# A change to a kernel

A Trainium2 kernel in Tile. Each change is traced through the code before it is run; then its result is given, and at the end why.

## The inputs

From the reference program:

~~~python
D_MODEL = 1024
BATCH = 1
SEQ = 1024
DEPTH = 1
DEC_BATCH = 8
DEC_SEQ = 1
PAST_LEN = 2048
PAGE_SIZE = 128
HEAD_DIM = 64
HEADS_PER_GROUP = 4
GROUPS = ((128, 1), (512, 4), (2048, 16))
N_GROUPS = len(GROUPS)
N_HEADS = HEADS_PER_GROUP * N_GROUPS
ATTN_WIDTH = N_HEADS * HEAD_DIM
ATTN_OUT_WIDTH = HEADS_PER_GROUP * HEAD_DIM
ROT_DIM = HEAD_DIM // 4
ROPE_THETA = 500000.0
C_CONV = D_MODEL
CONV_WIDTH = 31
D_FF = 2816
FFN_CONV_WIDTH = 3
EPS = 1e-6
NEG = -1e30
IN_WIDTH = 2 * C_CONV + 3 * ATTN_WIDTH + 2 * D_MODEL
SPLITS = (C_CONV, 2 * C_CONV, 2 * C_CONV + ATTN_WIDTH, 2 * C_CONV + 2 * ATTN_WIDTH,
          2 * C_CONV + 3 * ATTN_WIDTH, 2 * C_CONV + 3 * ATTN_WIDTH + D_MODEL)
kernel_name = 'hybrid_conformer_conv_dilated_swa_convffn_step'
_drawn_inputs = setup_inputs
def setup_inputs(seed: int = 0) -> dict:
    key = jax.random.key(seed)
    ks = iter(jax.random.split(key, 32))
    def nrm(shape, scale):
        return scale * jax.random.normal(next(ks), shape, jnp.float32)
    L = DEPTH
    w0, w1, w2 = GROUPS[0][0], GROUPS[1][0], GROUPS[2][0]
    kvs = lambda w: (L, DEC_BATCH, min(w, PAST_LEN), HEADS_PER_GROUP, HEAD_DIM)
    return {
        'x_prompt': nrm((BATCH, SEQ, D_MODEL), 1.0),
        'x_sample': nrm((DEC_BATCH, DEC_SEQ, D_MODEL), 1.0),
        'state_conv': nrm((L, DEC_BATCH, CONV_WIDTH - 1, C_CONV), 0.5),
        'cache_k_w128': nrm(kvs(w0), 1.0),
        'cache_v_w128': nrm(kvs(w0), 1.0),
        'cache_k_w512': nrm(kvs(w1), 1.0),
        'cache_v_w512': nrm(kvs(w1), 1.0),
        'cache_k_w2048': nrm(kvs(w2), 1.0),
        'cache_v_w2048': nrm(kvs(w2), 1.0),
        'state_ffn_conv': nrm((L, DEC_BATCH, FFN_CONV_WIDTH - 1, 2 * D_FF), 1.0),
        'g_mix': 1.0 + nrm((L, D_MODEL), 0.05),
        'w_in': nrm((L, D_MODEL, IN_WIDTH), D_MODEL ** -0.5),
        'w_dw': nrm((L, CONV_WIDTH, C_CONV), CONV_WIDTH ** -0.5),
        'b_dw': nrm((L, C_CONV), 0.02),
        'ln_g': 1.0 + nrm((L, C_CONV), 0.05),
        'ln_b': nrm((L, C_CONV), 0.02),
        'w_conv_out': nrm((L, C_CONV, D_MODEL), C_CONV ** -0.5),
        'w_attn_out': nrm((L, ATTN_OUT_WIDTH, D_MODEL), ATTN_OUT_WIDTH ** -0.5),
        'w_out': nrm((L, D_MODEL, D_MODEL), D_MODEL ** -0.5),
        'g_ffn': 1.0 + nrm((L, D_MODEL), 0.05),
        'w_up': nrm((L, D_MODEL, 2 * D_FF), D_MODEL ** -0.5),
        'w_fdw': nrm((L, FFN_CONV_WIDTH, 2 * D_FF), FFN_CONV_WIDTH ** -0.5),
        'b_fdw': nrm((L, 2 * D_FF), 0.02),
        'w_down': nrm((L, D_FF, D_MODEL), D_FF ** -0.5),
        'g_final': 1.0 + nrm((D_MODEL,), 0.05),
    }
def setup_inputs(seed=0):
    import zlib
    import numpy as np
    out = dict(_drawn_inputs(seed))
    spreads = {}
    factors = {'b_dw': 4.141, 'ln_g': 2.758, 'ln_b': 8.0, 'b_fdw': 4.031}
    for name, (base, spread) in spreads.items():
        noise = np.random.default_rng([zlib.crc32(name.encode()), seed]).standard_normal(out[name].shape)
        drawn = base * np.exp(spread * noise) if base else spread * noise
        out[name] = __import__('jax').numpy.asarray(drawn.astype(out[name].dtype))
    for name, factor in factors.items():
        out[name] = (out[name] * factor).astype(out[name].dtype)
    return out
~~~

## The kernel

This version passes the check below. Parts that the changes do not touch are left out, as marked.

~~~python
from collections import deque
from contextlib import ExitStack
import numpy as np
import concourse.bass as bass
import concourse.tile as tile
from concourse import mybir
from concourse._compat import with_exitstack
F32 = mybir.dt.float32
F32R = mybir.dt.float32r
AF = mybir.ActivationFunctionType
ALU = mybir.AluOpType
AX = mybir.AxisListType
P = 128
DM = 1024
SEQ = 1024
NS = 8
T = SEQ + NS
NC3 = 3
CW = T // NC3
KB = DM // P
DFF = 2816
NPAIR = DFF // P
EPS = 1e-6
NEG = -1e30
DILS = (1, 4, 16)
WINS = (128, 512, 2048)
SLOT = 1056
NSLOT = 32
WB = 3
PSA = {"mm": 4, "s": 1, "t": 1, "o": 1}
PSB = {"mm": 6, "s": 1, "t": 1}
ZB = 4
EARLY = 300
GAPS = (4, 3, 2)
LAG = 1
PACE = 3
POOLK = (0, 1, 2, 3)
TURNS = ((0, 0, 0, 1, 1, 1), (2, 2, 2, 2, 2, 3))
RATES = (2.6, 2)
R5 = 2.5
RA = (2.5, 2.5, 3, 3)
OMAJOR = 2
B_RATE = 1
FIN = ((0, 440), (440, 776), (776, T))
HALF = 64
OW = 2 * HALF + 4
CHUNKS = ((0, 2), (2, 6), (6, 12), (12, 18), (18, 22))
HT = T // 2
SUB = HT // 2
PLAIN = 2
class Queue:
    def __init__(self, engine, tie):
        self.engine, self.tie, self.held, self.last = engine, tie, False, None
    def __getattr__(self, name):
        op = getattr(self.engine, name)
        def issue(*args, **kwargs):
            ins = op(*args, **kwargs)
            if self.held:
                self.tie(self.last, ins)
                self.last = ins
            return ins
        return issue
@with_exitstack
def trunk_step(ctx: ExitStack, tc: tile.TileContext, A: dict):
    nc = tc.nc
    PS = bass.MemoryType.PSUM
    DR = bass.MemoryType.DRAM
    const = ctx.enter_context(tc.tile_pool(name="const", bufs=1))
    wp = ctx.enter_context(tc.tile_pool(name="wp", bufs=2))
    blk = ctx.enter_context(tc.tile_pool(name="blk", bufs=NSLOT))
    small = ctx.enter_context(tc.tile_pool(name="small", bufs=2))
    dram = ctx.enter_context(tc.tile_pool(name="dram", bufs=1, space=DR))
    psb = [tc.alloc_tile_pool(name="psa", bufs=1, space=PS)]
    ph = [tc.alloc_tile_pool(name="ph0", bufs=2)]
    def scratch(name, tag, w=4 * P):
        return ph[0].tile([P, w], F32, tag=tag, name=name)
    def slot(name, dt=F32, w=T):
        return blk.tile([P, SLOT], dt, tag="blk", name=name)[:, :w]
    psn = [PSA]
    def bank(name, tag="mm"):
        return psb[0].tile([P, 512], F32, tag=tag, name=name, bufs=psn[0][tag])
    def two_banks(name):
        return psb[0].tile([P, 2, 512], F32, tag="s", name=name, bufs=1)
    def wide(name):
        return psb[0].tile([P, NC3, 512], F32, tag="wide", name=name, bufs=2)
    def half_wide(name):
        return psb[0].tile([P, 512], F32, tag="wide", name=name, bufs=2)
    def v3(ap):
        return ap.rearrange("p (a b) -> p a b", a=NC3)
    later, second, third, taps = deque(), deque(), deque(), deque()
    def advance(queue):
        while queue:
            if callable(queue[0]):
                queue.popleft()()
                return
            try:
                next(queue[0])
                return
            except StopIteration:
                queue.popleft()
    def pump():
        advance(later)
        for _ in range(B_RATE):
            advance(second)
        advance(third)
        rate[1] += rate[0]
        while rate[1] >= 1:
            advance(taps)
            rate[1] -= 1
    rate = [0, 0]
    def drain():
        while later or second or third or taps:
            pump()
    def cs(c):
        return slice(c * CW, (c + 1) * CW)
    def load_const(name, shape):
        t = const.tile(list(shape), F32, name=f"c_{name}")
        nc.sync.dma_start(t, A[name])
        return t
# ... lines 120 to 122 left out
    anchor, last_tap = [None], [None]
    def after(first, then):
        if first is not None:
            tc.add_manual_dep(
                then.ins, first.ins.name,
                mybir.DependencyInfo(mybir.DependencyClass.NoSync, mybir.DependencyReason.DATA),
                reason="order",
            )
    def ready(first, then):
        tc.add_manual_dep(
            then.ins, first.ins.name,
            mybir.DependencyInfo(mybir.DependencyClass.Sync, mybir.DependencyReason.DATA),
            reason="together",
        )
    act, dve = Queue(nc.scalar, after), Queue(nc.vector, after)
    def hold(on):
        act.held = dve.held = on
        act.last = dve.last = None
    def fetch_w(src, name):
        n = src.shape[-1]
        raw = wp.tile([P, 1024], F32, tag="raw", name=f"raw_{name}")[:, :n]
        return raw, nc.sync.dma_start(raw, src)
    def w_tiles(name):
        return [wp.tile([P, 1024], F32R, tag=n, name=f"{n}_{name}", bufs=WB) for n in ("hi", "lo")]
    def split_w(raw, name, extra=False):
        if extra:
            hi, lo = (slot(f"{n}_{name}", F32R, 1024) for n in ("hi", "lo"))
        else:
            hi, lo = (t[:, :raw.shape[-1]] for t in w_tiles(name))
        with tc.high_priority(EARLY):
            act.activation(hi, raw, AF.Copy)
            dve.tensor_tensor(out=lo, in0=raw, in1=hi.bitcast(F32), op=ALU.subtract)
        return hi, lo
    def load_by_dma(src, name):
        raw, d = fetch_w(src, name)
        hi, lo = w_tiles(name)
        with tc.high_priority(EARLY):
            act.activation(hi, raw, AF.Copy)
            act.activation(lo, raw, AF.Copy, scale=-1.0)
            nc.gpsimd.dma_start(lo, src, accum_op=ALU.add)
        paced(d)
        return hi, lo
    def load_w(src, name, extra=False):
        raw, d = fetch_w(src, name)
        w = split_w(raw, name, extra)
        paced(d)
        return w
    def paced(d):
        n_weights[0] += 1
        if n_weights[0] % pace[0] == 0 and cache_jobs:
            dst, s = cache_jobs.pop(0)
            after(d, nc.sync.dma_start(dst, s))
    def product(ps, w, off, xh, xl, c, ks=None, late=False, behind=None):
        n = len(xh)
        sl = cs(c) if isinstance(c, int) else c
# ... lines 178 to 188 left out
    def mm_blocks(jobs, xh, xl):
        for c in range(NC3):
            for w, off, name, evac in jobs:
                ps = bank(f"{name}_{c}")
                product(ps, w, off, xh, xl, c)
                evac(c, ps[:, :CW])
                pump()
    def mm_wide(jobs, xh, xl, order):
        tiles = [wide(name) for _, _, name, _ in jobs]
        for j, c in order:
            w, off, _, evac = jobs[j]
            product(tiles[j][:, c, :], w, off, xh, xl, c)
            if c == NC3 - 1:
                evac(tiles[j][:, :, :CW])
    ONE = ((0, 0), (0, 1), (0, 2))
    def split(src, hi, lo):
        act.activation(hi, src, AF.Copy)
        dve.tensor_tensor(out=lo, in0=src, in1=hi.bitcast(F32), op=ALU.subtract)
    mean_col = const.tile([P, 1], F32, name="mean_col")
    nc.vector.memset(mean_col, 1.0 / DM)
    eps_col = const.tile([P, 1], F32, name="eps_col")
    nc.vector.memset(eps_col, EPS)
    onesm = const.tile([P, P], F32, name="onesm")
    nc.vector.memset(onesm, 1.0)
    TOFF = (0, 128, 216)
    ALL = (0, 1, 2)
    def offsets(n):
        return [*range(0, n - P + 1, P)] + [n - P] * (n % P > 0)
    def token_mean(s_tile, starts, name):
        ps = bank(f"tm_{name}", "t")
        for j, o in enumerate(starts):
            nc.tensor.matmul(ps[:, j:j + 1], s_tile[:, o:o + P], mean_col, start=True, stop=True)
        return ps[:, :len(starts)]
    def group_starts(*groups):
        return [c * CW + off for c in groups for off in TOFF]
    def rsqrt(ps, tmp):
        y, r, u = tmp
        act.activation(y, ps, AF.Sqrt, bias=eps_col)
        dve.reciprocal(r, y)
        dve.scalar_tensor_tensor(u, r, -0.5, r, ALU.mult, ALU.mult)
        dve.scalar_tensor_tensor(y, ps, EPS, u, ALU.add, ALU.mult)
        dve.scalar_tensor_tensor(r, y, 1.5, r, ALU.add, ALU.mult)
        return r
    def token_rstd(ps, name):
        t = small.tile([P, 3, 9], F32, tag="rs", name=f"rs_{name}")
        return rsqrt(ps, [t[:, i, :ps.shape[-1]] for i in range(3)])
    def spread(r, name, behind=None, n=CW, d=None, tag="s"):
        offs = offsets(n)
        m = len(offs)
        d = (scratch(f"diag_{name}", "sm", m * P) if d is None else d).rearrange("p (a b) -> p a b", a=m)
        dve.tensor_tensor(
            out=d,
            in0=ident.unsqueeze(1).broadcast_to([P, m, P]),
            in1=r.unsqueeze(2).broadcast_to([P, m, P]),
            op=ALU.mult,
        )
        ps = bank(f"sp_{name}", tag)
        for j, off in enumerate(offs):
            after(behind, nc.tensor.matmul(ps[:, off:off + P], onesm, d[:, j, :], start=True, stop=True))
        return ps[:, :n]
    def add_square(s, x, sl, first, name):
        n = sl.stop - sl.start
        if first:
            nc.scalar.activation(s[:, sl], x[:, sl], AF.Square)
            return
        if n == CW:
            q = scratch(f"sq_{name}", "pr", CW)
        else:
            q = scratch(f"sq_{name}", "ca", T)
        nc.scalar.activation(q, x[:, sl], AF.Square)
        nc.vector.tensor_tensor(out=s[:, sl], in0=s[:, sl], in1=q, op=ALU.add)
    def rms_rows(blocks, c, rps, gi, outs_h, outs_l, name, ks=range(KB)):
        ts = {}
        for i, k in enumerate((*ks, None)):
            if k is not None:
                ts[k] = scratch(f"nrm_{name}{k}{c}", "pk", CW)
                dve.scalar_tensor_tensor(ts[k], blocks[k][:, cs(c)], pv[:, gi, k:k + 1], rps, ALU.mult, ALU.mult)
            if i:
                split(ts[ks[i - 1]], outs_h[ks[i - 1]][:, cs(c)], outs_l[ks[i - 1]][:, cs(c)])
# ... lines 268 to 270 left out
    def load_x(c, ks=range(KB)):
        for k in ks:
            nc.sync.dma_start(xs[k][:, cs(c)], x_in[k][:, cs(c)])
    pv = load_const("pvec", [P, 7, KB])
    warm = const.tile([P, 1], F32, name="warm")
    nc.scalar.activation(warm, mean_col, AF.Sqrt)
    G_MIX, G_FFN, G_FIN, B_DW, LN_G, LN_B = range(6)
# ... lines 278 to 280 left out
    def load_rows(c):
        for off in TOFF:
            name = f"xrow{c}{off}"
            x_rows.append(scratch(name, "cu", T)[:, :DM] if len(x_rows) in (4, 5) else slot(name, F32, DM))
            nc.sync.dma_start(x_rows[-1], A["x_rows"][c * CW + off:c * CW + off + P])
    def load_first(o, name):
        first_w.append(fetch_w(w_in[o], name)[0])
    raw0 = scratch("raw_ag0", "ca", T)[:, :1024]
    PARTS = (slice(0, 2 * P), slice(2 * P, KB * P))
    nc.sync.dma_start(raw0[:, PARTS[0]], w_in[8][:, PARTS[0]])
    load_x(0, (0,))
    nc.sync.dma_start(raw0[:, PARTS[1]], w_in[8][:, PARTS[1]])
    load_x(0, range(1, KB))
    ident = load_const("ident", [P, P])
# ... lines 295 to 299 left out
    x_sum = small.tile([P, 9], F32, tag="mu", name="x_sum")
    def scaled_split(c, ks=range(KB), g=G_MIX):
        for k in ks:
            xk = xs[k][:, cs(c)]
            act.activation(hh[k][:, cs(c)], xk, AF.Copy, scale=pv[:, g, k:k + 1])
            dve.scalar_tensor_tensor(hl[k][:, cs(c)], xk, pv[:, g, k:k + 1], hh[k][:, cs(c)].bitcast(F32),
                                     ALU.mult, ALU.subtract)
# ... lines 307 to 309 left out
    def first_products(blocks, c):
        for i in blocks:
            pss[c, i] = bank(f"first{i}{c}")
            end[c] = product(pss[c, i], ws[i], 0, hh, hl, c, late=c == i == 0)
    def first_rows(c):
        for i in range(3 * c, 3 * c + 3):
            sq = scratch(f"sq_n1{i}", "ca", T)
            act.activation(sq[:, :DM], x_rows[i], AF.Square, scale=DM ** -0.5, accum_out=x_sum[:, i:i + 1])
        ps = spread(token_rstd(x_sum[:, 3 * c:3 * c + 3], f"n1{c}"), f"n1{c}", end[c])
        return lambda: act.activation(rows1[:, cs(c)], ps, AF.Copy)
    def first_evac(blocks, c):
        for i in blocks:
            dve.tensor_tensor(out=first_out[i][:, cs(c)], in0=pss[c, i][:, :CW], in1=rows1[:, cs(c)], op=ALU.mult)
    def rescale(c):
        rms_rows(xs, c, rows1[:, cs(c)], G_MIX, hh, hl, "n1")
    R1, R2 = (0, 1, 2), (3, 4)
    hold(True)
    hi0 = wp.tile([P, 1024], F32R, tag="hi", name="hi_ag0", bufs=WB)
    lo0 = wp.tile([P, 1024], F32R, tag="lo", name="lo_ag0", bufs=WB)
# ... lines 329 to 356 left out
    anchor[0] = dve.tensor_tensor(out=first_out[1], in0=first_out[1], in1=first_out[0], op=ALU.mult)
# ... lines 358 to 369 left out
    hsum = const.tile([P, KB, NS], F32, name="hsum")
    def history():
        for i in range(2):
            t = slot(f"hist{i}", F32, 960).rearrange("p (k b t) -> p k b t", k=4, b=NS)
            nc.sync.dma_start(t, A["conv_hist"][:, i * 960:(i + 1) * 960].rearrange("p (k b t) -> p k b t", k=4, b=NS))
            yield
            for k in range(4):
                nc.vector.tensor_tensor(out=t[:, k], in0=t[:, k],
                                        in1=wdw[:, 4 * i + k, 0:30].unsqueeze(1).broadcast_to([P, NS, 30]), op=ALU.mult)
                if k % 2:
                    yield
            nc.vector.tensor_reduce(out=hsum[:, 4 * i:4 * i + 4, :], in_=t, op=ALU.add, axis=AX.X)
            yield
    def rows_copy(dst, src, b0, b1, lead, part=(0, 1)):
        s = src[b0:b1, lead:].rearrange("b (p f) -> p b f", p=P)
        d = dst[b0:b1].rearrange("b (p f) -> p b f", p=P)
        n = s.shape[-1] // part[1]
        f = slice(part[0] * n, (part[0] + 1) * n)
        return d[:, :, f], s[:, :, f]
# ... lines 389 to 396 left out
    u_dram = [dram.tile([P, T], F32, name=f"u_dram{k}") for k in range(KB)]
    c_sum = scratch("c_sum", "ln", T)
    c_dram = [dram.tile([P, T], F32, name=f"c_dram{k}") for k in range(KB)]
    def in_jobs(*jobs, load=load_by_dma):
        mm_blocks([(load(w_in[o], name), 0, name, ev) for o, name, ev in jobs], hh, hl)
    def glu(j, sg=None, u=None):
        sg = sg or slot(f"sg{j}")
        u = u or slot(f"u{j}")
        def ev_gate(c, ps):
            nc.scalar.activation(sg[:, cs(c)], ps, AF.Sigmoid)
        def ev_lin(c, ps):
            anchor[0] = nc.vector.tensor_tensor(out=u[:, cs(c)], in0=ps, in1=sg[:, cs(c)], op=ALU.mult)
        def store():
            nc.gpsimd.dma_start(u_dram[j], u)
            nc.gpsimd.dma_start(A["o_u"][j], u[:, SEQ - 30:T])
        return ev_gate, ev_lin, store
    def conv_wide(j):
        w = wdw[:, j, :]
        u = scratch(f"cu{j}", "cu", T)
        nc.gpsimd.dma_start(u, u_dram[j])
        acc = scratch(f"ca{j}", "ca", T)
        nc.gpsimd.tensor_scalar(acc[:, :SEQ], u[:, :SEQ], w[:, 30:31], pv[:, B_DW, j:j + 1], ALU.mult, ALU.add)
        yield
        for d in range(1, 31):
            tap = nc.vector.scalar_tensor_tensor(
                acc[:, d:SEQ], u[:, :SEQ - d], w[:, 30 - d:31 - d], acc[:, d:SEQ], ALU.mult, ALU.add)
            after(anchor[0], tap)
            yield
        r = small.tile([P, NS], F32, tag="hr", name=f"hr{j}")
        last_tap[0] = tap
        after(tap, nc.vector.scalar_tensor_tensor(r, u[:, SEQ:T], w[:, 30:31], hsum[:, j, :], ALU.mult, ALU.add))
        nc.vector.tensor_scalar(acc[:, SEQ:T], r, pv[:, B_DW, j:j + 1], None, ALU.add)
        if j == 0:
            nc.scalar.activation(c_sum, acc, AF.Copy)
        else:
            nc.vector.tensor_tensor(out=c_sum, in0=c_sum, in1=acc, op=ALU.add)
        nc.gpsimd.dma_start(c_dram[j], acc)
    glus = [glu(0, *first_out[:2]), glu(1, *first_out[2:4]), glu(2, first_out[4])]
    for j in range(KB):
        if j > 2:
            glus.append(glu(j))
            in_jobs((8 + j, f"ag{j}", glus[j][0]))
        if j > 1:
            in_jobs((j, f"al{j}", glus[j][1]))
        if j == 0:
            taps.append(history())
            rate[0] = RATES[0]
        glus[j][2]()
        taps.append(conv_wide(j))
        if j == 2:
            rope_c, rope_s = slot("rope_c"), slot("rope_s")
            nc.sync.dma_start(rope_c, A["rope"][0])
            nc.sync.dma_start(rope_s, A["rope"][1])
    def perm(ap, g):
        return ap[:, :SEQ].rearrange("p (m r) -> p r m", r=DILS[g])
    def major(ap, g):
        return ap[:, :SEQ].rearrange("p (r m) -> p r m", r=DILS[g])
    def rope(t, g, name):
        p = slot(f"{name}p")
        nc.vector.stream_shuffle(p, t, [i ^ 8 for i in range(32)])
        nc.vector.tensor_tensor(out=t, in0=t, in1=rope_c, op=ALU.mult)
        nc.vector.tensor_tensor(out=p, in0=p, in1=rope_s, op=ALU.mult)
        if g == 0:
            nc.vector.tensor_tensor(out=t, in0=t, in1=p, op=ALU.add)
            return t
        r = slot(f"{name}r")
        nc.vector.tensor_tensor(out=major(r, g), in0=perm(t, g), in1=perm(p, g), op=ALU.add)
        nc.vector.tensor_tensor(out=r[:, SEQ:T], in0=t[:, SEQ:T], in1=p[:, SEQ:T], op=ALU.add)
        return r
    def copy_to(t, scale):
        def ev(c, ps):
            nc.scalar.activation(t[:, cs(c)], ps, AF.Copy, scale=scale)
        return ev
    o_dram = [[dram.tile([SEQ, OW], F32, name=f"o_dram{g}{p}") for p in range(2)] for g in range(3)]
    ss_dram = [dram.tile([2 * NS, 3, P + 1], F32, name=f"ss_dram{p}") for p in range(2)]
    pp_dram = [dram.tile([2, 3, NS, P + 1], F32, name=f"pp_dram{p}") for p in range(2)]
    v_own = const.tile([P, 6, NS], F32, name="v_own")
    def write_kv(t, g, p, kv):
        if g == 0:
            nc.gpsimd.dma_start(A[f"o_{kv}p128"][p], t[:, SEQ - P:SEQ])
        elif g == 1:
            nc.gpsimd.dma_start(A[f"o_{kv}p512"][p], t[:, :SEQ].rearrange("p (r m) -> p r m", r=4)[:, :, P:])
        else:
            nc.gpsimd.dma_start(A[f"o_{kv}p2048"][p], t[:, :SEQ])
        nc.gpsimd.dma_start(A[f"o_{kv}new"][2 * g + p], t[:, SEQ:T])
    def attention_unit(g, p):
# ... lines 483 to 490 left out
        if g:
# ... lines 492 to 494 left out
            vt = vr
        nc.vector.tensor_copy(v_own[:, b, :], vt[:, SEQ:T])
        write_kv(vt, g, p, "v")
        v = slot(f"vk{b}", F32, SEQ).rearrange("p (i c) -> p i c", c=P)
        ot = slot(f"ot{b}", F32, 8 * OW).rearrange("p (i c) -> p i c", c=OW)
        def values():
            ps = two_banks(f"vtr{b}")
            for i in range(8):
                nc.tensor.transpose(ps[:, i // 4, i % 4 * P:(i % 4 + 1) * P], vt[:, i * P:(i + 1) * P], ident)
            nc.scalar.activation(v, ps.rearrange("p h (i c) -> p (h i) c", c=P), AF.Copy)
        def keys(i):
            prev = (g == 0 and i > 0) or (g == 1 and i % 2 == 1)
            return (2 * P if prev else P), ((i - 1) * P if prev else i * P), prev
        probs, turned, exps = {}, {}, {}
        def scores(i, run, extra):
            nk, k0, prev = keys(i)
            mask = mask_d if g == 2 else (mask_b if prev else mask_b[:, P:])
            sm = scratch(f"sm{b}{i}", "sm").rearrange("p (h k) -> p h k", h=2)
            mx = ot[:, i, 2 * HALF:2 * HALF + 2]
            den = ot[:, i, 2 * HALF + 2:2 * HALF + 4]
            sps = two_banks(f"s{b}{i}")
            for h in range(2):
                hs = slice(h * HALF, (h + 1) * HALF)
                after(run[0], nc.tensor.matmul(sps[:, h, :nk], q[hs, i * P:(i + 1) * P], k[hs, k0:k0 + nk],
                                               start=True, stop=True))
            for products in extra:
                products(sps[:2 * NS, 0, 2 * P:3 * P + 1])
            extra.clear()
            for h in range(2):
                nc.vector.tensor_tensor_reduce(
                    out=sm[:, h, :nk], in0=sps[:, h, :nk], in1=mask, scale=1.0, scalar=-3e38,
                    op0=ALU.add, op1=ALU.max, accum_out=mx[:, h:h + 1])
            nm = small.tile([P, 2], F32, tag="nm", name=f"nm{b}{i}")
            anchor[0] = free[0] = nc.vector.tensor_scalar(nm, mx, -1.0, None, ALU.mult)
            probs[i] = scratch(f"pr{b}{i}", "pr").rearrange("p (h k) -> p h k", h=2)
            for h in range(2):
                exps[i] = nc.scalar.activation(probs[i][:, h, :nk], sm[:, h, :nk], AF.Exp, bias=nm[:, h:h + 1],
                                               accum_out=den[:, h:h + 1])
        def turn(i, run, gate):
            nk = keys(i)[0]
            tps = bank(f"pt{b}{i}", "t")
            for h in range(2):
                for kb in range(nk // P):
                    o = h * nk + kb * P
                    ins = nc.tensor.transpose(tps[:, o:o + P], probs[i][:, h, kb * P:(kb + 1) * P], ident)
                    for first in gate:
                        ready(first, ins)
                    after(run[0], ins)
            run[0] = ins
            turned[i] = scratch(f"pk{b}{i}", "pk")
            nc.scalar.activation(turned[i][:, :2 * nk], tps[:, :2 * nk], AF.Copy)
        def weigh(i, run, gate):
            nk, k0, _ = keys(i)
            ops = bank(f"o{b}{i}", "o")
            for h in range(2):
                for kb in range(nk // P):
                    o = h * nk + kb * P
                    run[0] = nc.tensor.matmul(ops[:, h * HALF:(h + 1) * HALF], turned[i][:, o:o + P],
                                              v[:, k0 // P + kb, h * HALF:(h + 1) * HALF],
                                              start=(kb == 0), stop=(kb == nk // P - 1))
                    for ins in gate:
                        ready(ins, run[0])
            nc.scalar.activation(ot[:, i, :2 * HALF], ops[:, :2 * HALF], AF.Copy)
        parts = {"scores": scores, "turn": turn, "weigh": weigh, "exps": exps}
        def store():
            if g == 0:
                nc.gpsimd.dma_start(o_dram[g][p].rearrange("(i t) c -> t i c", t=P), ot)
            elif g == 1:
                nc.gpsimd.dma_start(
                    o_dram[g][p].rearrange("(b j r) c -> j r b c", j=P, r=4),
                    ot.rearrange("p (r b) c -> p r b c", b=2))
            else:
                dst = o_dram[g][p].rearrange("(m t a) c -> a m t c", m=HALF, a=2)
                for a in range(2):
                    nc.gpsimd.dma_start(dst[a], ot[a * HALF:(a + 1) * HALF])
        def sample_scores():
            kc = slot(f"kc{b}", F32, NS * (P + 1)).rearrange("p (b j) -> p b j", b=NS)
            nc.sync.dma_start(kc[:, :, :P], A["kT"][b].rearrange("p (b j) -> p b j", b=NS))
            nc.vector.tensor_copy(kc[:, :, P:P + 1], k[:, SEQ:T].unsqueeze(2))
            qb = small.tile([P, 2 * NS * (NS + 1)], F32, tag="qb", name=f"qb{b}", bufs=1)
            nc.gpsimd.memset(qb, 0.0)
            qv = qb[:, :NS * (2 * NS + 1)].rearrange("p (b x) -> p b x", x=2 * NS + 1)
            for h in range(2):
                hs = slice(h * HALF, (h + 1) * HALF)
                nc.vector.tensor_copy(qv[hs, :, h * NS:h * NS + 1], q[hs, SEQ:T].unsqueeze(2))
            def products(sps):
                for i in range(NS):
                    nc.tensor.matmul(sps, qb[:, i * 2 * NS:(i + 1) * 2 * NS], kc[:, i, :],
                                     start=(i == 0), stop=(i == NS - 1))
                sc = small.tile([2 * NS, P + 1], F32, tag="sc", name=f"sc{b}", bufs=1)
                nc.vector.tensor_copy(sc, sps)
                nc.gpsimd.dma_start(ss_dram[p][:, g, :], sc)
            return products
        later.extend([lambda: None] * (3 if not units else 0))
        parts["samples"] = sample_scores
        units.append((parts, store))
# ... lines 591 to 594 left out
    units, extra, free = [], [], [None]
    STEPS = 6 * 8
# ... lines 597 to 621 left out
    def combine(p):
# ... lines 623 to 635 left out
        st = small.tile([P, 8, 8, 2], F32, tag="cmb", name=f"cmb{p}", bufs=1)
        mxs = [o[:, :, 2 * HALF:2 * HALF + 2] for o in parts]
        dens = [o[:, :, 2 * HALF + 2:2 * HALF + 4] for o in parts]
        m, f, den, t = st[:, 0], [st[:, 1 + g] for g in range(3)], st[:, 4], st[:, 5]
        after(anchor[0], nc.vector.tensor_tensor(out=m, in0=mxs[0], in1=mxs[1], op=ALU.max))
        nc.vector.tensor_tensor(out=m, in0=m, in1=mxs[2], op=ALU.max)
        for g in range(3):
            nc.vector.tensor_tensor(out=f[g], in0=mxs[g], in1=m, op=ALU.subtract)
        nc.scalar.activation(st[:, 1:4], st[:, 1:4], AF.Exp)
        sst = small.tile([2 * NS, 4], F32, tag="sst", name=f"sst{p}")
        nc.vector.tensor_reduce(out=sst[:, 0:1], in_=ssp, op=ALU.max, axis=AX.XY, negate=True)
        nc.scalar.activation(ssp, ssp, AF.Exp, bias=sst[:, 0:1], accum_out=sst[:, 1:2])
        yield
        nc.vector.tensor_tensor(out=den, in0=f[0], in1=dens[0], op=ALU.mult)
        for g in (1, 2):
            nc.vector.tensor_tensor(out=t, in0=f[g], in1=dens[g], op=ALU.mult)
            nc.vector.tensor_tensor(out=den, in0=den, in1=t, op=ALU.add)
        nc.vector.reciprocal(den, den)
        yield
        os_ = []
        for g in range(3):
            nc.vector.tensor_tensor(out=f[g], in0=f[g], in1=den, op=ALU.mult)
            o = parts[g][:, :, :2 * HALF].rearrange("p i (h d) -> p i h d", h=2)
            nc.vector.tensor_tensor(out=o, in0=o, in1=f[g].unsqueeze(3).broadcast_to([P, 8, 2, HALF]), op=ALU.mult)
            os_.append(parts[g][:, :, :2 * HALF])
            yield
        nc.vector.tensor_tensor(out=os_[0], in0=os_[0], in1=os_[1], op=ALU.add)
        nc.vector.tensor_tensor(out=os_[0], in0=os_[0], in1=os_[2], op=ALU.add)
# ... lines 664 to 667 left out
        for _ in range(GAPS[1]):
            yield
        ps = two_banks(f"otr{p}")
        for i in range(8):
            nc.tensor.transpose(ps[:, i // 4, i % 4 * P:(i % 4 + 1) * P], os_[0][:, i, :], ident)
        split(ps.rearrange("p a b -> p (a b)"), oT_h[:, :SEQ], oT_l[:, :SEQ])
        yield
        third.append(sample_out(p))
    def sample_out(p):
        while taps:
            yield
        acc = small.tile([P, 4, NS], F32, tag="so", name=f"so{p}")
        vcs, pbs = [], []
        def load(g):
            vc, pb = (scratch(f"{n}{g}{p}", t, T).rearrange("p (b j) -> p b j", b=NS)
                      for n, t in (("vc", "cu"), ("pb", "ca")))
            nc.sync.dma_start(vc[:, :, :P], A["vT"][2 * g + p].rearrange("p (b j) -> p b j", b=NS))
            for h in range(2):
                nc.gpsimd.dma_start(pb[h * HALF:(h + 1) * HALF], pp_dram[p][h, g].partition_broadcast(HALF))
            vcs.append(vc)
            pbs.append(pb)
        load(0)
        load(1)
        yield
        yield
        for g in range(3):
            vc, pb = vcs[g], pbs[g]
            after(last_tap[0], nc.vector.tensor_copy(vc[:, :, P:P + 1], v_own[:, 2 * g + p, :].unsqueeze(2)))
            for i in range(NS):
                after(last_tap[0], nc.vector.tensor_tensor_reduce(
                    out=pb[:, i, :], in0=pb[:, i, :], in1=vc[:, i, :], scale=1.0, scalar=0.0,
                    op0=ALU.mult, op1=ALU.add, accum_out=acc[:, g, i:i + 1]))
            if g == 0:
                load(2)
            yield
        nc.vector.tensor_tensor(out=acc[:, 3], in0=acc[:, 0], in1=acc[:, 1], op=ALU.add)
        nc.vector.tensor_tensor(out=acc[:, 3], in0=acc[:, 3], in1=acc[:, 2], op=ALU.add)
        split(acc[:, 3], oh[p][:, SEQ:T], ol[p][:, SEQ:T])
    c_norm = []
    def layer_norm():
        while taps:
            yield
        mub = scratch("mub", "ln", T)
        for c in ALL:
            ps = bank(f"lm{c}", "sto"[c])
            nc.tensor.matmul(ps[:, :CW], onesm, c_sum[:, cs(c)], start=True, stop=True)
            nc.scalar.activation(mub[:, cs(c)], ps[:, :CW], AF.Copy, scale=1.0 / DM)
        yield
        vs = scratch("vs", "ln", T)
        for k in range(KB):
            d = slot(f"cn{k}")
            c_norm.append(d)
            nc.gpsimd.dma_start(d, c_dram[k])
            with tc.high_priority(EARLY):
                nc.vector.tensor_tensor(out=d, in0=d, in1=mub, op=ALU.subtract)
                add_square(vs, d, slice(0, T), k == 0, f"lv{k}")
            if k % 2:
                yield
        for _ in range(GAPS[2]):
            yield
        rl = token_rstd(token_mean(vs, group_starts(*ALL), "lv"), "lv")
        yield
        yield
        rb = scratch("rb", "ln", T)
        for c in ALL:
            nc.scalar.activation(rb[:, cs(c)], spread(rl[:, 3 * c:3 * c + 3], f"lv{c}", tag="sto"[c]), AF.Copy)
        yield
        for k in range(KB):
            d = c_norm[k]
            with tc.high_priority(EARLY):
                nc.vector.tensor_tensor(out=d, in0=d, in1=rb, op=ALU.mult)
            if k % 2:
                yield
    rate[0] = RATES[1]
    for p, g in ((0, 0), (1, 0), (0, 1), (1, 1), (0, 2), (1, 2)):
        rate[0] = R5 if (p, g) == (1, 2) else RATES[1]
        attention_unit(g, p)
    for n in range(STEPS, STEPS + 3):
        later.append(lambda n=n: step(n))
    later.append(lambda: second.append(layer_norm()))
    sa_dram = [dram.tile([P, T], F32, name=f"sa_dram{k}") for k in range(KB)]
    mb_dram = [dram.tile([P, T], F32, name=f"mb_dram{k}") for k in range(KB)]
    sb_dram = [dram.tile([P, T], F32, name=f"sb_dram{k}") for k in range(KB)]
    last_sig = [None]
    def sig_to(t):
        def ev(c, ps):
            last_sig[0] = nc.scalar.activation(t[:, cs(c)], ps, AF.Sigmoid)
        return ev
    def times(t):
        def ev(c, ps):
            with tc.high_priority(EARLY):
                nc.vector.tensor_tensor(out=t[:, cs(c)], in0=ps, in1=t[:, cs(c)], op=ALU.mult)
        return ev
# ... lines 761 to 776 left out
    def swish(k):
        d = c_norm[k]
        after(last_sig[0], nc.scalar.activation(d, d, AF.Silu, scale=pv[:, LN_G, k:k + 1], bias=pv[:, LN_B, k:k + 1]))
        sh.append(slot(f"sh{k}", F32R))
        last_sig[0] = nc.scalar.activation(sh[k], d, AF.Copy)
    def rest(k):
        sl_.append(slot(f"sl{k}", F32R))
        nc.vector.tensor_tensor(out=sl_[k], in0=c_norm[k], in1=sh[k].bitcast(F32), op=ALU.subtract)
# ... lines 785 to 805 left out
    ph[0] = tc.alloc_tile_pool(name="ph1", bufs=1)
    mh, ml = [], []
    for j in range(KB):
# ... lines 809 to 813 left out
        a, b = slot(f"mh{j}", F32R), slot(f"ml{j}", F32R)
        def merge(sl, sa=sa, mb=mb, a=a, b=b):
            nc.vector.tensor_tensor(out=mb[:, sl], in0=mb[:, sl], in1=sa[:, sl], op=ALU.add)
            split(mb[:, sl], a[:, sl], b[:, sl])
        def gate(c, ps, ev=times(sa), merge=merge):
            ev(c, ps)
            merge(cs(c))
# ... lines 821 to 826 left out
    NO = 2 * NPAIR
# ... lines 828 to 840 left out
    psb[0] = tc.alloc_tile_pool(name="psc", bufs=1, space=PS, reuse_waits="tile")
    x1 = [slot(f"xr{j}") for j in range(KB)]
    x1_dram = [dram.tile([P, T], F32, name=f"x1_dram{k}") for k in range(KB)]
    g_dram = [dram.tile([P, T], F32, name=f"g_dram{j}") for j in range(NPAIR)]
    def add_to(t):
        def ev(ps):
            nc.vector.tensor_tensor(out=v3(t), in0=ps, in1=v3(t), op=ALU.add)
        return ev
    s2 = slot("s2")
    def out_job(j):
        nc.sync.dma_start(x1[j], x_in[j])
        return load_w(A["w_out"][j], f"wo{j}"), 0, f"xo{j}", add_to(x1[j])
    END = range(KB - 3, KB)
# ... lines 854 to 864 left out
    psb[0] = tc.alloc_tile_pool(name="psg", bufs=1, space=PS, reuse_waits="tile")
    def residual(c):
        for i, j in enumerate(END):
            w, off, _, _ = last[i]
            ps = bank(f"xo_{c}{j}")
            last_xo[0] = product(ps, w, off, mh, ml, c)
            nc.vector.tensor_tensor(out=x1[j][:, cs(c)], in0=ps[:, :CW], in1=x1[j][:, cs(c)], op=ALU.add)
            nc.gpsimd.dma_start(x1_dram[j][:, cs(c)], x1[j][:, cs(c)])
            add_square(s2, x1[j], cs(c), False, f"n2{j}{c}")
        r = token_rstd(token_mean(s2, group_starts(c), f"n2{c}"), f"n2{c}")
        nc.scalar.activation(rows2[:, cs(c)], spread(r, f"n2{c}"), AF.Copy)
    def normed(c):
        for k in range(KB + 1):
            if k < KB:
                xk = x1[k][:, cs(c)]
                nc.vector.scalar_tensor_tensor(xk, xk, pv[:, G_FFN, k:k + 1], rows2[:, cs(c)], ALU.mult, ALU.mult)
            if k:
                split(x1[k - 1][:, cs(c)], h2h[k - 1][:, cs(c)], h2l[k - 1][:, cs(c)])
# ... lines 883 to 888 left out
    def big(name):
        return ph[0].tile([P, T], F32, tag="z", name=name, bufs=ZB)
    def narrow_conv(o, z, acc, behind=None):
        after(behind, nc.scalar.activation(acc, z, AF.Identity, scale=wfd[:, o, 2:3], bias=bfd[:, o:o + 1]))
        for d, r in ((1, 1), (2, 0)):
            b = acc[:, d:SEQ]
            nc.vector.scalar_tensor_tensor(b, z[:, :SEQ - d], wfd[:, o, r:r + 1], b, ALU.mult, ALU.add)
        nc.vector.scalar_tensor_tensor(acc[:, SEQ:], z[:, SEQ:], wfd[:, o, 2:3], fpre[:, o, :], ALU.mult, ALU.add)
        nc.vector.tensor_copy(zt[:, o, :], z[:, SEQ - 2:])
        return acc
    def gated(j, ga, va):
        nc.scalar.activation(ga, ga, AF.Silu)
        nc.vector.tensor_tensor(out=va, in0=va, in1=ga, op=ALU.mult)
        nc.gpsimd.dma_start(g_dram[j], va)
# ... lines 903 to 910 left out
    def half(t, n):
        return t[:, n * HT:(n + 1) * HT]
    t5 = [slot(f"t5f{i}") for i in range(2)]
    T2, T7, T4 = [], [], []
    with tc.high_priority(2 * EARLY):
        for i in range(4):
            b11, b12 = half(x1[i], 0), half(x1[i], 1)
            b21, b22 = half(x1[i + 4], 0), half(x1[i + 4], 1)
            f7, f2, f4 = (ph[0].tile([P, HT], F32, tag=n, name=f"{n}t{i}") for n in ("s1", "s2", "s4"))
# ... lines 920 to 930 left out
        product(ps, w, 0, h2h, h2l, c, behind=last_xo[0])
        nc.scalar.activation(zs[3][:, cs(c)], ps[:, :CW], AF.Copy)
    for i in range(4):
        split(half(t5[i // 2], i % 2), half(h2h[i], 1), half(h2l[i], 1))
    def plain_conv(j, behind=None):
        gated(j, *[narrow_conv(plain[i][0], zs[i], slot(f"{plain[i][1]}c"), behind) for i in (2 * j, 2 * j + 1)])
    def rows_of(tiles):
        return [half(t, 0) for t in tiles], [half(t, 1) for t in tiles]
# ... lines 939 to 944 left out
    psb[0] = tc.alloc_tile_pool(name="psu", bufs=1, space=PS, reuse_waits="tile")
    def pair_weights(j, behind):
# ... lines 947 to 950 left out
        sa, sb = (ph[0].tile([P, 1024], F32, tag=n, name=f"{n}{j}") for n in ("sa", "sb"))
# ... lines 952 to 965 left out
        return w1, w2, w3, split_w(a22, f"wd{j}")
    def strassen_product(ps, w, off, x, first):
        xh, xl = x
        for s in range(2):
            for k in range(4):
                for i in range(3):
                    wk = w[i // 2][:, (off + k) * P:(off + k + 1) * P]
                    xk = (xl if i == 1 else xh)[k][:, s * SUB:(s + 1) * SUB]
                    nc.tensor.matmul(ps[:, s, :SUB], wk, xk, start=(first and k == 0 and i == 0),
                                     stop=(k == 3 and i == 2), skip_group_check=True)
    gh, gl = [None] * NPAIR, [None] * NPAIR
    def load_g(j):
        g = slot(f"g{j}")
        nc.sync.dma_start(g, g_dram[j])
        gh[j] = slot(f"gh{j}", F32R)
        gl[j] = slot(f"gl{j}", F32R) if j < CHUNKS[0][1] else ph[0].tile([P, T], F32R, tag="gl", name=f"gl{j}", bufs=7)
        split(g, gh[j], gl[j])
    x1 = [None] * KB
    def load_x1(o):
        if o < KB and x1[o] is None:
            x1[o] = slot(f"xs{o}")
            nc.sync.dma_start(x1[o], x1_dram[o])
    def v2(ap):
        return ap.rearrange("p (a b) -> p a b", a=2)
    c11_done = [None]
    def strassen_pair(j):
        w1, w2, w3, w4 = pair_weights(j, c11_done[0])
        first, last = j == PLAIN, j == NPAIR - 1
        a, b, c = (psb[0].tile([P, 2, 512], F32, tag="q", name=f"q{n}{j}", bufs=4) for n in "abc")
        d = psb[0].tile([P, 2, 512], F32, tag="q", name=f"qd{j}", bufs=4) if first or last else None
        pa, pb, pc, pd = (t[:, :, :SUB] if t is not None else None for t in (a, b, c, d))
        s1, s2, s4 = (v2(ph[0].tile([P, HT], F32, tag=n, name=f"{n}_{j}")) for n in ("s1", "s2", "s4"))
        zg, zv = big(f"ug{j}z"), big(f"uv{j}z")
        c11, c12, c21, c22 = v2(half(zg, 0)), v2(half(zg, 1)), v2(half(zv, 0)), v2(half(zv, 1))
        def take(out, ps, scale=1.0):
            with tc.high_priority(EARLY):
                return nc.scalar.activation(out, ps, AF.Copy, scale=scale)
        def add(out, x, y, op=ALU.add):
            with tc.high_priority(EARLY):
                return nc.vector.tensor_tensor(out=out, in0=x, in1=y, op=op)
# ... lines 1006 to 1055 left out
    psb[0] = ctx.enter_context(tc.tile_pool(name="psd", bufs=1, space=PS, reuse_waits="tile"))
    ph[0].release()
    ph[0] = ctx.enter_context(tc.tile_pool(name="ph2", bufs=2, reuse_waits="tile"))
    def down_jobs(ci):
        a, b = CHUNKS[ci]
        nk = b - a
        per = max(1, 8 // nk)
        for oo in range(KB // per):
            n = per * nk * P
            w = load_w(A["w_down"][:, a * DM + oo * n:a * DM + oo * n + n], f"wd{ci}{oo}")
            for o in range(oo * per, oo * per + per):
                load_x1(o)
                yield w, (o % per) * nk, f"dn{ci}{o}", add_to(x1[o])
                load_x1(o + 1)
    def down(ci):
        a, b = CHUNKS[ci]
        nxt = deque(range(*CHUNKS[ci + 1]))
        for i, job in enumerate(down_jobs(ci)):
            mm_wide([job], gh[a:b], gl[a:b], ONE)
            if i and nxt:
                load_g(nxt.popleft())
        if ci:
            pace[0] = 1
# ... lines 1079 to 1083 left out
    first, tiles = jobs[:2], [wide(f"dn_{i}") for i in range(2)]
# ... lines 1085 to 1096 left out
    LAST = len(FIN) - 1
    def tokens(c):
        return slice(*FIN[c])
    def last_block(o, c, ps):
        w, off, _, _ = jobs[o]
        sl = tokens(c)
        product(ps, w, off, gh[a:b], gl[a:b], sl)
        xk = x1[o][:, sl]
        evac = nc.vector.tensor_tensor(out=xk, in0=ps[:, :sl.stop - sl.start], in1=xk, op=ALU.add)
        q = s3q[:, :sl.stop - sl.start]
        nc.scalar.activation(q, xk, AF.Square)
        nc.vector.tensor_tensor(out=s3[:, sl], in0=s3[:, sl], in1=q, op=ALU.add)
        for _ in range(min(len(todo), TURNS[c - 1][o - OMAJOR])):
            todo.popleft()(evac)
    def last_rows(c, k, behind):
        xk = x1[k][:, tokens(c)]
        if k in POOLK:
            nc.scalar.activation(xk, xk, AF.Copy, scale=pv[:, G_FIN, k:k + 1])
            nc.gpsimd.tensor_tensor(out=xk, in0=xk, in1=rows2[:, tokens(c)], op=ALU.mult)
        else:
            after(behind, nc.vector.scalar_tensor_tensor(
                xk, xk, pv[:, G_FIN, k:k + 1], rows2[:, tokens(c)], ALU.mult, ALU.mult))
        nc.sync.dma_start(A["o_y"][k][:, tokens(c)], xk)
    def last_rstd(c):
        n = FIN[c][1] - FIN[c][0]
        return token_rstd(token_mean(s3, [FIN[c][0] + o for o in offsets(n)], f"n3{c}"), f"n3{c}")
# ... lines 1123 to 1129 left out
        todo.extend(lambda behind, c=c, k=k: last_rows(c, k, behind) for k in range(KB))
    turned, yg = [], {}
    t0, n = FIN[LAST][0], FIN[LAST][1] - FIN[LAST][0]
    def scale_out(o):
        yg[o] = slot(f"yg{o}", F32, n)
        nc.scalar.activation(yg[o], x1[o][:, tokens(LAST)], AF.Copy, scale=pv[:, G_FIN, o:o + 1])
    def turn_out(o):
        for i, off in enumerate(offsets(n)):
            nc.tensor.transpose(turned[o // 4][:, i, o % 4 * P:(o % 4 + 1) * P], yg[o][:, off:off + P], ident)
# ... lines 1139 to 1164 left out
_OUTS = {
# ... lines 1166 to 1175 left out
def _chan(v, n):
    return v.reshape(n, P).T
def _tiles(w):
    k, o = w.shape
    return w.reshape(k // P, P, o // P, P).transpose(2, 1, 0, 3).reshape(o // P, P, k)
# ... lines 1181 to 1228 left out
    kT, vT = [], []
# ... lines 1230 to 1236 left out
        vs = v[:, ::d].reshape(NS, P, 2, P)
# ... lines 1238 to 1262 left out
def kernel(**inputs):
# ... lines 1264 to 1268 left out
    for name, a in arrays.items():
        args[name] = nc.dram_tensor(name, a.shape, mybir.dt.from_np(a.dtype), kind="ExternalInput").ap()
    for name, shape in _OUTS.items():
        args[name] = nc.dram_tensor(name, shape, F32, kind="ExternalOutput").ap()
# ... lines 1273 to 1277 left out
~~~

## The check

Each version is built for the chip and then run in the instruction-level simulator with its race detector on. The run must end, and the outputs must be finite and agree with the reference within bounds. A version can fail by a data race, a semaphore race, a deadlock, NaN or inf, wrong values, a read of memory that it has not written, or a refusal by the build. The simulator fills memory that was never written with NaN and refuses most reads of bytes that still belong to an earlier tile. Tile gives a tile its slot at its first write; tiles of one tag take their slots in the order in which the code first writes them, while other ready work may be reordered; a deadlock over slots is found when the kernel is built. The race detector takes semaphore waits and drains, with what follows from them, as order. Queue order serves between TensorE's matmuls and transposes, except in the row-tile case below; on another engine it does not order a compute instruction's write after an earlier compute instruction's read, whatever the distance. It also counts as data races, when nothing orders them, two engines on one PSUM bank and 32-partition quadrant, reads included; two matmuls from different row tiles of one tiling mode into one bank and quadrant; and two Pool instructions in which different Q7 cores both read or both write the same 16 partitions, the cores being counted from each operand's start partition. A wait on an engine's compute instruction covers its earlier compute instructions. Most reads of SBUF or PSUM bytes last written under another tensor's name are refused, padding included.

## Change 1, to the kernel above

~~~diff
--- before.py
+++ after.py
@@ -33,6 +33,7 @@
 EARLY = 300
 GAPS = (4, 3, 2)
 LAG = 1
+KEPT = 6
 PACE = 3
 POOLK = (0, 1, 2, 3)
 TURNS = ((0, 0, 0, 1, 1, 1), (2, 2, 2, 2, 2, 3))
@@ -246,15 +247,13 @@
         for j, off in enumerate(offs):
             after(behind, nc.tensor.matmul(ps[:, off:off + P], onesm, d[:, j, :], start=True, stop=True))
         return ps[:, :n]
-    def add_square(s, x, sl, first, name):
+    def add_square(s, x, sl, first, name, q=None):
         n = sl.stop - sl.start
         if first:
             nc.scalar.activation(s[:, sl], x[:, sl], AF.Square)
             return
-        if n == CW:
+        if q is None:
             q = scratch(f"sq_{name}", "pr", CW)
-        else:
-            q = scratch(f"sq_{name}", "ca", T)
         nc.scalar.activation(q, x[:, sl], AF.Square)
         nc.vector.tensor_tensor(out=s[:, sl], in0=s[:, sl], in1=q, op=ALU.add)
     def rms_rows(blocks, c, rps, gi, outs_h, outs_l, name, ks=range(KB)):
@@ -430,7 +429,10 @@
             nc.scalar.activation(c_sum, acc, AF.Copy)
         else:
             nc.vector.tensor_tensor(out=c_sum, in0=c_sum, in1=acc, op=ALU.add)
-        nc.gpsimd.dma_start(c_dram[j], acc)
+        if j < KEPT:
+            nc.gpsimd.dma_start(c_dram[j], acc)
+        convs.append(acc)
+    convs = []
     glus = [glu(0, *first_out[:2]), glu(1, *first_out[2:4]), glu(2, first_out[4])]
     for j in range(KB):
         if j > 2:
@@ -520,16 +522,17 @@
             for products in extra:
                 products(sps[:2 * NS, 0, 2 * P:3 * P + 1])
             extra.clear()
-            for h in range(2):
-                nc.vector.tensor_tensor_reduce(
-                    out=sm[:, h, :nk], in0=sps[:, h, :nk], in1=mask, scale=1.0, scalar=-3e38,
-                    op0=ALU.add, op1=ALU.max, accum_out=mx[:, h:h + 1])
             nm = small.tile([P, 2], F32, tag="nm", name=f"nm{b}{i}")
-            anchor[0] = free[0] = nc.vector.tensor_scalar(nm, mx, -1.0, None, ALU.mult)
             probs[i] = scratch(f"pr{b}{i}", "pr").rearrange("p (h k) -> p h k", h=2)
-            for h in range(2):
-                exps[i] = nc.scalar.activation(probs[i][:, h, :nk], sm[:, h, :nk], AF.Exp, bias=nm[:, h:h + 1],
-                                               accum_out=den[:, h:h + 1])
+            with tc.high_priority(EARLY):
+                for h in range(2):
+                    nc.vector.tensor_tensor_reduce(
+                        out=sm[:, h, :nk], in0=sps[:, h, :nk], in1=mask, scale=1.0, scalar=-3e38,
+                        op0=ALU.add, op1=ALU.max, accum_out=mx[:, h:h + 1])
+                anchor[0] = free[0] = nc.vector.tensor_scalar(nm, mx, -1.0, None, ALU.mult)
+                for h in range(2):
+                    exps[i] = nc.scalar.activation(probs[i][:, h, :nk], sm[:, h, :nk], AF.Exp, bias=nm[:, h:h + 1],
+                                                   accum_out=den[:, h:h + 1])
         def turn(i, run, gate):
             nk = keys(i)[0]
             tps = bank(f"pt{b}{i}", "t")
@@ -542,7 +545,8 @@
                     after(run[0], ins)
             run[0] = ins
             turned[i] = scratch(f"pk{b}{i}", "pk")
-            nc.scalar.activation(turned[i][:, :2 * nk], tps[:, :2 * nk], AF.Copy)
+            with tc.high_priority(EARLY):
+                nc.scalar.activation(turned[i][:, :2 * nk], tps[:, :2 * nk], AF.Copy)
         def weigh(i, run, gate):
             nk, k0, _ = keys(i)
             ops = bank(f"o{b}{i}", "o")
@@ -554,7 +558,8 @@
                                               start=(kb == 0), stop=(kb == nk // P - 1))
                     for ins in gate:
                         ready(ins, run[0])
-            nc.scalar.activation(ot[:, i, :2 * HALF], ops[:, :2 * HALF], AF.Copy)
+            with tc.high_priority(EARLY):
+                nc.scalar.activation(ot[:, i, :2 * HALF], ops[:, :2 * HALF], AF.Copy)
         parts = {"scores": scores, "turn": turn, "weigh": weigh, "exps": exps}
         def store():
             if g == 0:
@@ -673,28 +678,31 @@
         split(ps.rearrange("p a b -> p (a b)"), oT_h[:, :SEQ], oT_l[:, :SEQ])
         yield
         third.append(sample_out(p))
+    pbs = []
     def sample_out(p):
-        while taps:
+        while len(c_norm) < KB:
             yield
+        if not pbs:
+            pbs.extend(slot(f"pb{i}") for i in range(2))
         acc = small.tile([P, 4, NS], F32, tag="so", name=f"so{p}")
-        vcs, pbs = [], []
+        vcs = {}
         def load(g):
-            vc, pb = (scratch(f"{n}{g}{p}", t, T).rearrange("p (b j) -> p b j", b=NS)
-                      for n, t in (("vc", "cu"), ("pb", "ca")))
-            nc.sync.dma_start(vc[:, :, :P], A["vT"][2 * g + p].rearrange("p (b j) -> p b j", b=NS))
+            vcs[g] = scratch(f"vc{g}{p}", "cu", T).rearrange("p (b j) -> p b j", b=NS)
+            nc.gpsimd.dma_start(vcs[g][:, :, :P], A["vT"][2 * g + p].rearrange("p (b j) -> p b j", b=NS))
+            pb = pbs[(3 * p + g) % 2].rearrange("p (b j) -> p b j", b=NS)
             for h in range(2):
                 nc.gpsimd.dma_start(pb[h * HALF:(h + 1) * HALF], pp_dram[p][h, g].partition_broadcast(HALF))
-            vcs.append(vc)
-            pbs.append(pb)
         load(0)
         load(1)
         yield
-        yield
+        while len(sums_done) < KB:
+            yield
         for g in range(3):
-            vc, pb = vcs[g], pbs[g]
-            after(last_tap[0], nc.vector.tensor_copy(vc[:, :, P:P + 1], v_own[:, 2 * g + p, :].unsqueeze(2)))
+            vc, pb = vcs[g], pbs[(3 * p + g) % 2].rearrange("p (b j) -> p b j", b=NS)
+            behind = sums_done[-1]
+            after(behind, nc.vector.tensor_copy(vc[:, :, P:P + 1], v_own[:, 2 * g + p, :].unsqueeze(2)))
             for i in range(NS):
-                after(last_tap[0], nc.vector.tensor_tensor_reduce(
+                after(behind, nc.vector.tensor_tensor_reduce(
                     out=pb[:, i, :], in0=pb[:, i, :], in1=vc[:, i, :], scale=1.0, scalar=0.0,
                     op0=ALU.mult, op1=ALU.add, accum_out=acc[:, g, i:i + 1]))
             if g == 0:
@@ -703,10 +711,17 @@
         nc.vector.tensor_tensor(out=acc[:, 3], in0=acc[:, 0], in1=acc[:, 1], op=ALU.add)
         nc.vector.tensor_tensor(out=acc[:, 3], in0=acc[:, 3], in1=acc[:, 2], op=ALU.add)
         split(acc[:, 3], oh[p][:, SEQ:T], ol[p][:, SEQ:T])
-    c_norm = []
+    c_norm, sums_done = [], []
     def layer_norm():
+        while len(convs) < KEPT:
+            yield
+        for k in range(KEPT):
+            d = slot(f"cn{k}")
+            nc.gpsimd.dma_start(d, c_dram[k])
+            c_norm.append(d)
         while taps:
             yield
+        c_norm.extend(convs[KEPT:])
         mub = scratch("mub", "ln", T)
         for c in ALL:
             ps = bank(f"lm{c}", "sto"[c])
@@ -714,13 +729,12 @@
             nc.scalar.activation(mub[:, cs(c)], ps[:, :CW], AF.Copy, scale=1.0 / DM)
         yield
         vs = scratch("vs", "ln", T)
+        sqs = [slot(f"sq_lv{i}") for i in range(2)]
         for k in range(KB):
-            d = slot(f"cn{k}")
-            c_norm.append(d)
-            nc.gpsimd.dma_start(d, c_dram[k])
+            d = c_norm[k]
             with tc.high_priority(EARLY):
-                nc.vector.tensor_tensor(out=d, in0=d, in1=mub, op=ALU.subtract)
-                add_square(vs, d, slice(0, T), k == 0, f"lv{k}")
+                sums_done.append(nc.vector.tensor_tensor(out=d, in0=d, in1=mub, op=ALU.subtract))
+                add_square(vs, d, slice(0, T), k == 0, f"lv{k}", sqs[k % 2])
             if k % 2:
                 yield
         for _ in range(GAPS[2]):
~~~

### Trace

1. The diff, hunk by hunk.
- `KEPT = 6` is new.
- `add_square` gains `q`. With `q is None` it takes tag "pr", CW wide. Its "ca" branch goes.
- `conv_wide` stores `acc` to `c_dram[j]` only for j < 6 and appends every `acc` to `convs`.
- `scores`, `turn` and `weigh` put the vector and scalar work under `high_priority(EARLY)`. Buffers are unchanged.
- `sample_out` waits for `c_norm` and then `sums_done`. `pb` moves from tag "ca" to two shared blk slots. The vT load moves from `nc.sync` to `nc.gpsimd`.
- `layer_norm` loads cn0 to cn5 before the taps end, takes `convs[6:]` directly, and takes two blk slots for squares.

2. `add_square` widths. Printed callers are `layer_norm`, which now passes `sqs[k % 2]` ([P, T], cut from 1056 columns), and `residual`, which passes `cs(c)`, where n = 344 = CW. At k = 0 `first` is true, so `vs` is written whole by Square and q is unused. At k = 1 sqs[1] is written and then read, at k = 2 sqs[0], at k = 7 sqs[1]. Does any caller pass a range of T without q? It would pair a 344-column q with 1032 columns. Lines 854 to 864 are left out and may contain a call, so nothing is concluded from them. The printed callers agree in shape.

3. Who writes `c_norm[6]` and `c_norm[7]`? In `conv_wide(6)` the Pool `tensor_scalar` writes acc[:, :1024], taps d = 1..30 update it, and `tensor_scalar(acc[:, SEQ:T], ...)` writes the last 8 columns. All 1032 columns are written under the tile's own name. The `c_sum` add reads them before the append. The later in-place subtraction of `mub` comes after that read in the code and on the same tile, so Tile sees the dependency. c_dram[6] and c_dram[7] are never written. Are they read? The only printed load is `for k in range(KEPT)`, k = 0..5, so they are not.

4. Tag "ca", two buffers. Conv accumulators 0..7 rotate: acc6 needs acc4 released and acc7 needs acc5. acc4 and acc5 end with their `c_dram` stores, since their `c_norm` entries are separate slots filled from DRAM. acc6 and acc7 then hold both buffers until `swish` and `rest`. A later "ca" tile would wait on them. The earlier claimants were the squares of `layer_norm` and `pb`. The squares come from `slot(f"sq_lv{i}")`, and `pb` comes from `slot(f"pb{i}")`. No printed "ca" request remains after acc7, so the suspected cycle closes there.

5. Order of `convs`. `taps` is a deque and `advance` works only its head, so convs finish as 0, 1, ... 7. The loop `while len(convs) < KEPT` ends after conv 5. The second loop ends when `taps` is empty, and then `convs[6:]` has exactly two members. The `StopIteration` that pops a generator follows its append, so an empty `taps` implies that both are present. `c_norm` is then 8 long.

6. Can the Python waits spin for ever? `sample_out` at the head of `third` waits for 8 entries of `c_norm`. `layer_norm` enters `second` through `later`, and `pump` advances `later`, `second`, `third` and `taps` separately. `layer_norm` waits only for convs and taps. It appends to `sums_done` at all eight k without asking `third` for anything. Whether `combine` sits in `second` or `third` is left out. In `second` it would precede `layer_norm` and end by itself; its printed body has no conditional wait. In `third` it would at most stand behind `sample_out(0)`, which is freed by `second`. Neither placement makes a loop.

7. `sample_out` buffers. p = 0 uses pb0, pb1, pb0; p = 1 uses pb1, pb0, pb1. At p = 0, g = 0, eight reductions rewrite and read pb0. Then `load(2)` overwrites pb0 by DMA for g = 2. This is write after read on one tile by another engine, which Tile tracks and gives a semaphore. At p = 1, `load(0)` rewrites pb1 after p = 0, g = 1, tracked the same way. Each pb receives both 64-partition halves, 8 x 129 = 1032 columns, before reading. For `vc`, columns 0..127 of each block come from the DMA and column 128 from `tensor_copy`. Tag "cu" has two buffers: vc0, vc1, then vc2 after the reductions of g = 0. `vcs` is a dict indexed by g, filled for 0, 1, 2. All bytes have writers.

8. The vT load on GpSimd. It is an fp32 to fp32 plain copy between DRAM and SBUF, which SWDGE takes. The Trainium skill (DMA: Bandwidth & Descriptors) says that DMAs on one queue are not ordered with each other. The reader is ordered by the completion semaphore that Tile makes, and the two halves of pb are disjoint. It closes.

9. The edges `after(behind, ...)`. `behind` is `sums_done[-1]`, the subtraction on tile 7, a VectorE instruction earlier in the code. The constrained ones are VectorE too. Does the subtraction depend on `sample_out`? It needs `mub`, hence `c_sum`, hence the taps. No backward edge results. `mub` and `vs` in tag "ln": c_sum, mub, then vs in c_sum's buffer after the `lm` matmuls, and rb in mub's buffer after the eighth subtraction. No new claimant appears there.

10. High priority in attention. In `scores` the reductions read `sps` after both matmuls, `nm` reads `mx`, and Exp reads `sm` and `nm`. Priority changes only the choice among ready work; the dependencies and PSUM semaphores remain. `nm`, `sm` and `pr` get slots at first write in tag order, and moving the `probs` tile() call up does not move its write. `anchor[0]` is still set before a later tap uses it. No race arises.

11. blk slots, 32 of them. Long-lived around `layer_norm`: hh and hl 16, cn0 to cn5 6, pb 2, squares 2, oh and ol up to 4: 30. Before: 16 + 8 + 4 = 28. `combine` holds three parts and possibly `ssp`. Is there a cycle? The squares are released once the sums end, and these need no further blk slot. After that 28 remain, and three parts with `ssp` reach at most 32. The sum is exact, and sigmoid outputs with their stores are transient, so they leave without needing a slot that others hold. pb is held until `sample_out(1)`, which follows `combine(1)`. If `combine(1)` had to get oh1 and ol1 while pb is held, the count is still at most 32 with everything above but the squares included. Lines 591 to 621 and 761 to 805 decide other live slots and are left out. No cycle is shown, but the margin is thin.

12. Pool life. acc6 and acc7 live in "ph0" while `swish` and `rest` read them. `ph[0] = tc.alloc_tile_pool(name="ph1", bufs=1)` follows the definitions. The calls and the release lie in lines 785 to 805, left out. Nothing printed shows a release ahead of `rest(7)`.

13. Weighing. No certain fault was found. The riskiest new access is the in-place normalisation of acc6 and acc7 in tag "ca", closed by the squares and pb taking `slot(...)` and by `c_norm.extend(convs[KEPT:])` after the taps are empty. The remaining risks are a slot deadlock from step 11, then the hidden release or the hidden wide `add_square`. The forecast is a pass, with deadlock the likeliest failure.

Verdict before the run: it passes the check (chance of passing: 66 in 100).

### Result

The version passed the check.

## Why change 1 passed

A near version deadlocked:

~~~text
DeadlockException: Deadlock detected!
Tile sq_lv1_6170 (needed by I-6171, InstActivation from kernel.py::259) is waiting for a slot of tag 'ca' of pool 'ph0' (bufs=2); all of that tag's slots are held by ca6_4615, ca7_5363.
Tile ob0_1_6867 (needed by I-6868, InstMatmult from kernel.py::187) is waiting for a slot of tag 'mm' of pool 'psa' (bufs=4); all of that tag's slots are held by ob0_0_6859, ob5_0_6821, ob5_1_6829, ob5_2_6837.
Tile hi_wco2_7185 (needed by I-7187, InstActivation from kernel.py::58) is waiting for a slot of tag 'hi' of pool 'wp' (bufs=3); all of that tag's slots are held by hi_wat0_6855, hi_wco0_6996, hi_wco1_7091.
[cut]
~~~

From that version to this one:

~~~diff
--- before.py
+++ after.py
@@ -248,13 +248,11 @@
             after(behind, nc.tensor.matmul(ps[:, off:off + P], onesm, d[:, j, :], start=True, stop=True))
         return ps[:, :n]
-    def add_square(s, x, sl, first, name):
+    def add_square(s, x, sl, first, name, q=None):
         n = sl.stop - sl.start
         if first:
             nc.scalar.activation(s[:, sl], x[:, sl], AF.Square)
             return
-        if n == CW:
+        if q is None:
             q = scratch(f"sq_{name}", "pr", CW)
-        else:
-            q = scratch(f"sq_{name}", "ca", T)
         nc.scalar.activation(q, x[:, sl], AF.Square)
         nc.vector.tensor_tensor(out=s[:, sl], in0=s[:, sl], in1=q, op=ALU.add)
@@ -732,9 +730,10 @@
         yield
         vs = scratch("vs", "ln", T)
+        sqs = [slot(f"sq_lv{i}") for i in range(2)]
         for k in range(KB):
             d = c_norm[k]
             with tc.high_priority(EARLY):
                 sums_done.append(nc.vector.tensor_tensor(out=d, in0=d, in1=mub, op=ALU.subtract))
-                add_square(vs, d, slice(0, T), k == 0, f"lv{k}")
+                add_square(vs, d, slice(0, T), k == 0, f"lv{k}", sqs[k % 2])
             if k % 2:
                 yield
~~~

The easiest place to break is tag "ca" of pool ph0, with bufs=2. `convs.append(acc)` and `c_norm.extend(convs[KEPT:])` keep accumulators 6 and 7 in it until `rest`, the last printed reader of `c_norm[k]`. A later "ca" tile therefore has to wait for those readers.

In the near version, `add_square` took its square from `scratch(f"sq_{name}", "ca", T)`. The message shows this directly: sq_lv1_6170 waits for "ca", whose slots are held by ca6_4615 and ca7_5363. The k = 0 call takes no q, so k = 1 is the first to ask. The two accumulators cannot be freed without the normalisation, which needs `vs` and so needs that square. The waits of ob0_1 and hi_wco2 are likely consequences.

In this version the squares come from `sqs = [slot(f"sq_lv{i}") for i in range(2)]`, passed as `sqs[k % 2]`, and `pb` also comes from `slot`. No printed "ca" request follows ca7, so the cycle has no start. The squares are free again after the eight sums.

The deciding rule comes from the code's buffer count and the message: once all slots of a tag are held, a further tile gets one only when an earlier tile of its tag is released. Tile finds the cycle while building, so nothing reaches a chip. This version on a chip: not run.

The trace in hindsight. The forecast was right. Step 4 decided it: it found acc6 and acc7 holding both "ca" buffers and named `slot(f"sq_lv{i}")` and `slot(f"pb{i}")` as what closes the cycle. The near version's message confirms the holders. Step 11 rests on left-out lines and a guess about which blk tiles are live; its sums 16 + 6 + 2 + 2 + 4 = 30 and 16 + 8 + 4 = 28 add up, but "The sum is exact" was not shown by printed lines. The pass settles its slot deadlock doubt for the build, and step 2's hidden callers and step 12's hidden pool release as well. Step 6 left open which queue holds `combine`; the pass shows only that it ends.

To carry over. When a change keeps tiles of a rotating tag alive past their old store, count the holders against bufs and check that every later request of that tag is not itself needed to release them.
